# Moving the final sum-of-squares block of the second norm from ScalarE to VectorE at the end of the output projection

A Trainium2 kernel in raw Bass, reviewed for correctness before it was run.

## The reference

~~~python
import jax, jax.numpy as jnp
from jax import lax
import numpy as np
D_MODEL = 2048
BATCH = 1
SEQ = 512
DEPTH = 1
GRID_W = 64
CTX_LEN = 256
MLA_HEADS = 8
MLA_NOPE = 128
MLA_ROPE = 64
MLA_QK_DIM = MLA_NOPE + MLA_ROPE
MLA_V = 128
MLA_Q_RANK = 512
MLA_KV_RANK = 256
NA_HEADS = 8
NA_HEAD_DIM = 128
NA_KH = 8
NA_KW = 16
MLA_OUT = MLA_HEADS * MLA_V
NA_WIDTH = NA_HEADS * NA_HEAD_DIM
MIX_WIDTH = MLA_OUT + NA_WIDTH
IN_MLA = MLA_Q_RANK + MLA_KV_RANK + MLA_ROPE
IN_WIDTH = IN_MLA + 3 * NA_WIDTH
N_EXPERTS = 16
EC_CAPACITY_FACTOR = 2
D_EXPERT = 1024
ROPE_THETA = 10000.0
EPS = 1e-6
Q_BLOCK = 128
N_MOD = 6
MLA_SCALE = MLA_QK_DIM ** -0.5
NA_SCALE = NA_HEAD_DIM ** -0.5
kernel_name = "hybrid_mla_natten_ec_moe_dit"
def rms_norm(x, g):
    xf = x.astype(jnp.float32)
    y = xf * lax.rsqrt(jnp.mean(xf * xf, axis=-1, keepdims=True) + EPS)
    return (y * g.astype(jnp.float32)).astype(x.dtype)
def modulate(x, shift, scale):
    return x * (1 + scale) + shift
def axial_rope_tables(n_tokens):
    t = jnp.arange(n_tokens)
    row = (t // GRID_W).astype(jnp.float32)
    col = (t % GRID_W).astype(jnp.float32)
    n_freq = MLA_ROPE // 4
    inv = ROPE_THETA ** (-jnp.arange(n_freq, dtype=jnp.float32) / n_freq)
    ang = jnp.concatenate([row[:, None] * inv, col[:, None] * inv], axis=-1)
    return jnp.cos(ang), jnp.sin(ang)
def apply_rope(x, cos, sin):
    half = MLA_ROPE // 2
    c = cos[:, None, :].astype(x.dtype)
    s = sin[:, None, :].astype(x.dtype)
    x1, x2 = x[..., :half], x[..., half:]
    return jnp.concatenate([x1 * c - x2 * s, x1 * s + x2 * c], axis=-1)
def rope_tail(t, cos, sin):
    return jnp.concatenate([t[..., :MLA_NOPE], apply_rope(t[..., MLA_NOPE:], cos, sin)], axis=-1)
def mla_q(p, g_qa, w_qb, g_q, cos, sin):
    B, T, _ = p.shape
    cq = p[..., :MLA_Q_RANK]
    q = (rms_norm(cq, g_qa) @ w_qb).reshape(B, T, MLA_HEADS, MLA_QK_DIM)
    q = rms_norm(q, g_q)
    if cos is not None:
        q = rope_tail(q, cos, sin)
    return q
def mla_kv(p, g_kva, w_kvb, g_k, cos, sin):
    B, T, _ = p.shape
    ckv = p[..., MLA_Q_RANK:MLA_Q_RANK + MLA_KV_RANK]
    k_pe = p[..., MLA_Q_RANK + MLA_KV_RANK:IN_MLA]
    kv = (rms_norm(ckv, g_kva) @ w_kvb).reshape(B, T, MLA_HEADS, MLA_NOPE + MLA_V)
    k_nope, v = kv[..., :MLA_NOPE], kv[..., MLA_NOPE:]
    k_pe = jnp.broadcast_to(k_pe[:, :, None, :], (B, T, MLA_HEADS, MLA_ROPE))
    k = rms_norm(jnp.concatenate([k_nope, k_pe], axis=-1), g_k)
    if cos is not None:
        k = rope_tail(k, cos, sin)
    return k, v
def na_q(p, g_q):
    B, T, _ = p.shape
    q = p[..., IN_MLA:IN_MLA + NA_WIDTH].reshape(B, T, NA_HEADS, NA_HEAD_DIM)
    return rms_norm(q, g_q)
def na_kv(p, g_k):
    B, T, _ = p.shape
    k = p[..., IN_MLA + NA_WIDTH:IN_MLA + 2 * NA_WIDTH].reshape(B, T, NA_HEADS, NA_HEAD_DIM)
    v = p[..., IN_MLA + 2 * NA_WIDTH:IN_WIDTH].reshape(B, T, NA_HEADS, NA_HEAD_DIM)
    return rms_norm(k, g_k), v
def context_attn(q, k, v, scale):
    s = jnp.einsum('bqhd,bkhd->bhqk', q, k, preferred_element_type=jnp.float32) * scale
    p = jax.nn.softmax(s, axis=-1).astype(v.dtype)
    return jnp.einsum('bhqk,bkhd->bqhd', p, v)
def dense_attn_with_ctx(q, k, v, k_ctx, v_ctx, scale):
    B, T, H, Dk = q.shape
    Dv = v.shape[-1]
    nb = T // Q_BLOCK
    k_all = jnp.concatenate([k, k_ctx], axis=1)
    v_all = jnp.concatenate([v, v_ctx], axis=1)
    qb = q.reshape(B, nb, Q_BLOCK, H, Dk).transpose(1, 0, 2, 3, 4)
    def block(qi):
        s = jnp.einsum('bqhd,bkhd->bhqk', qi, k_all, preferred_element_type=jnp.float32) * scale
        p = jax.nn.softmax(s, axis=-1).astype(v_all.dtype)
        return jnp.einsum('bhqk,bkhd->bqhd', p, v_all)
    o = lax.map(block, qb)
    return o.transpose(1, 0, 2, 3, 4).reshape(B, T, H, Dv)
def neighbourhood_attn_with_ctx(q, k, v, k_ctx, v_ctx, rpb, rows):
    B, T, H, D = q.shape
    kh = min(NA_KH, rows)
    kw = NA_KW
    n_loc = kh * kw
    qg = q.reshape(B, rows, GRID_W, H, D)
    kg = k.reshape(B, rows, GRID_W, H, D)
    vg = v.reshape(B, rows, GRID_W, H, D)
    col = jnp.arange(GRID_W)
    col_start = jnp.clip(col - kw // 2, 0, GRID_W - kw)
    col_idx = col_start[:, None] + jnp.arange(kw)[None, :]
    col_off = col_idx - col[:, None] + (NA_KW - 1)
    def row_block(r):
        rs = jnp.clip(r - kh // 2, 0, rows - kh)
        qr = lax.dynamic_index_in_dim(qg, r, axis=1, keepdims=False)
        kband = lax.dynamic_slice_in_dim(kg, rs, kh, axis=1)
        vband = lax.dynamic_slice_in_dim(vg, rs, kh, axis=1)
        kwin = kband[:, :, col_idx]
        vwin = vband[:, :, col_idx]
        row_off = rs + jnp.arange(kh) - r + (NA_KH - 1)
        bias = rpb[:, row_off[None, :, None], col_off[:, None, :]]
        s_loc = jnp.einsum('bqhd,brqwhd->bhqrw', qr, kwin,
                           preferred_element_type=jnp.float32) * NA_SCALE
        s_loc = s_loc + bias[None].astype(jnp.float32)
        s_ctx = jnp.einsum('bqhd,bkhd->bhqk', qr, k_ctx,
                           preferred_element_type=jnp.float32) * NA_SCALE
        s = jnp.concatenate([s_loc.reshape(B, H, GRID_W, n_loc), s_ctx], axis=-1)
        p = jax.nn.softmax(s, axis=-1).astype(v.dtype)
        p_loc = p[..., :n_loc].reshape(B, H, GRID_W, kh, kw)
        p_ctx = p[..., n_loc:]
        return (jnp.einsum('bhqrw,brqwhd->bqhd', p_loc, vwin)
                + jnp.einsum('bhqk,bkhd->bqhd', p_ctx, v_ctx))
    o = lax.map(row_block, jnp.arange(rows))
    return o.transpose(1, 0, 2, 3, 4).reshape(B, T, H, D)
def merge_heads(o_mla, o_na, g_out_mla, g_out_na, w_out):
    B, T = o_mla.shape[:2]
    a = rms_norm(o_mla.reshape(B, T, MLA_OUT), g_out_mla)
    b = rms_norm(o_na.reshape(B, T, NA_WIDTH), g_out_na)
    return jnp.concatenate([a, b], axis=-1) @ w_out
def expert_choice_ffn(h, w_router, w_gate, w_up, w_down):
    B, T, D = h.shape
    cap = EC_CAPACITY_FACTOR * T // N_EXPERTS
    aff = jax.nn.softmax(jnp.einsum('btd,de->bte', h, w_router,
                                    preferred_element_type=jnp.float32), axis=-1)
    g, idx = lax.top_k(aff.transpose(0, 2, 1), cap)
    xs = jax.vmap(lambda hb, ib: hb[ib])(h, idx)
    a = jnp.einsum('becd,edf->becf', xs, w_gate)
    u = jnp.einsum('becd,edf->becf', xs, w_up)
    y = jnp.einsum('becf,efd->becd', jax.nn.silu(a) * u, w_down) * g[..., None].astype(h.dtype)
    return jax.vmap(lambda yb, ib: jnp.zeros((T, D), yb.dtype).at[ib.reshape(-1)].add(yb.reshape(-1, D)))(y, idx)
def setup_inputs(seed: int = 0) -> dict:
    key = jax.random.key(seed)
    ks = jax.random.split(key, 32)
    f32 = jnp.float32
    D = D_MODEL
    def nrm(k, shape, scale):
        return jax.random.normal(k, shape, f32) * scale
    def gain(k, shape):
        return 1.0 + 0.02 * jax.random.normal(k, shape, f32)
    return {
        "x": nrm(ks[0], (BATCH, SEQ, D), 1.0),
        "c": nrm(ks[1], (BATCH, D), 1.0),
        "ctx": nrm(ks[2], (BATCH, CTX_LEN, D), 1.0),
        "c_ctx": nrm(ks[3], (D,), 1.0),
        "w_mod": nrm(ks[4], (DEPTH, D, N_MOD * D), 0.5 * D ** -0.5),
        "b_mod": nrm(ks[5], (DEPTH, N_MOD * D), 0.01),
        "g_norm1": gain(ks[6], (DEPTH, D)),
        "w_in": nrm(ks[7], (DEPTH, D, IN_WIDTH), D ** -0.5),
        "g_qa": gain(ks[8], (DEPTH, MLA_Q_RANK)),
        "w_qb": nrm(ks[9], (DEPTH, MLA_Q_RANK, MLA_HEADS * MLA_QK_DIM), MLA_Q_RANK ** -0.5),
        "g_kva": gain(ks[10], (DEPTH, MLA_KV_RANK)),
        "w_kvb": nrm(ks[11], (DEPTH, MLA_KV_RANK, MLA_HEADS * (MLA_NOPE + MLA_V)), MLA_KV_RANK ** -0.5),
        "g_q_mla": gain(ks[12], (DEPTH, MLA_QK_DIM)),
        "g_k_mla": gain(ks[13], (DEPTH, MLA_QK_DIM)),
        "g_q_na": gain(ks[14], (DEPTH, NA_HEAD_DIM)),
        "g_k_na": gain(ks[15], (DEPTH, NA_HEAD_DIM)),
        "rpb_na": nrm(ks[16], (DEPTH, NA_HEADS, 2 * NA_KH - 1, 2 * NA_KW - 1), 0.1),
        "g_out_mla": gain(ks[17], (DEPTH, MLA_OUT)),
        "g_out_na": gain(ks[18], (DEPTH, NA_WIDTH)),
        "w_out": nrm(ks[19], (DEPTH, MIX_WIDTH, D), MIX_WIDTH ** -0.5),
        "g_norm2": gain(ks[20], (DEPTH, D)),
        "w_router": nrm(ks[21], (DEPTH, D, N_EXPERTS), D ** -0.5),
        "w_gate": nrm(ks[22], (DEPTH, N_EXPERTS, D, D_EXPERT), D ** -0.5),
        "w_up": nrm(ks[23], (DEPTH, N_EXPERTS, D, D_EXPERT), D ** -0.5),
        "w_down": nrm(ks[24], (DEPTH, N_EXPERTS, D_EXPERT, D), D_EXPERT ** -0.5),
    }
def reference(x, c, ctx, c_ctx, w_mod, b_mod, g_norm1, w_in, g_qa, w_qb, g_kva, w_kvb,
              g_q_mla, g_k_mla, g_q_na, g_k_na, rpb_na, g_out_mla, g_out_na, w_out,
              g_norm2, w_router, w_gate, w_up, w_down):
    B, T, D = x.shape
    rows = T // GRID_W
    cos, sin = axial_rope_tables(T)
    for l in range(DEPTH):
        last = l == DEPTH - 1
        mod_lat = (jax.nn.silu(c) @ w_mod[l] + b_mod[l]).reshape(B, N_MOD, 1, D)
        mod_ctx = (jax.nn.silu(c_ctx)[None] @ w_mod[l] + b_mod[l]).reshape(1, N_MOD, 1, D)
        h = modulate(rms_norm(x, g_norm1[l]), mod_lat[:, 0], mod_lat[:, 1])
        hc = modulate(rms_norm(ctx, g_norm1[l]), mod_ctx[:, 0], mod_ctx[:, 1])
        p_lat = h @ w_in[l]
        p_ctx = hc @ w_in[l]
        q_m = mla_q(p_lat, g_qa[l], w_qb[l], g_q_mla[l], cos, sin)
        k_m, v_m = mla_kv(p_lat, g_kva[l], w_kvb[l], g_k_mla[l], cos, sin)
        kc_m, vc_m = mla_kv(p_ctx, g_kva[l], w_kvb[l], g_k_mla[l], None, None)
        o_m = dense_attn_with_ctx(q_m, k_m, v_m, kc_m, vc_m, MLA_SCALE)
        q_n = na_q(p_lat, g_q_na[l])
        k_n, v_n = na_kv(p_lat, g_k_na[l])
        kc_n, vc_n = na_kv(p_ctx, g_k_na[l])
        o_n = neighbourhood_attn_with_ctx(q_n, k_n, v_n, kc_n, vc_n, rpb_na[l], rows)
        x = x + mod_lat[:, 2] * merge_heads(o_m, o_n, g_out_mla[l], g_out_na[l], w_out[l])
        if not last:
            oc_m = context_attn(mla_q(p_ctx, g_qa[l], w_qb[l], g_q_mla[l], None, None), kc_m, vc_m, MLA_SCALE)
            oc_n = context_attn(na_q(p_ctx, g_q_na[l]), kc_n, vc_n, NA_SCALE)
            ctx = ctx + mod_ctx[:, 2] * merge_heads(oc_m, oc_n, g_out_mla[l], g_out_na[l], w_out[l])
        h2 = modulate(rms_norm(x, g_norm2[l]), mod_lat[:, 3], mod_lat[:, 4])
        x = x + mod_lat[:, 5] * expert_choice_ffn(h2, w_router[l], w_gate[l], w_up[l], w_down[l])
        if not last:
            hc2 = modulate(rms_norm(ctx, g_norm2[l]), mod_ctx[:, 3], mod_ctx[:, 4])
            ctx = ctx + mod_ctx[:, 5] * expert_choice_ffn(hc2, w_router[l], w_gate[l], w_up[l], w_down[l])
    return x
_drawn_inputs = setup_inputs
def setup_inputs(seed=0):
    import zlib
    import numpy as np
    out = dict(_drawn_inputs(seed))
    spreads = {}
    factors = {'b_mod': 3.359,
     'g_norm1': 8.0,
     'g_qa': 8.0,
     'g_kva': 8.0,
     'g_q_mla': 8.0,
     'g_k_mla': 8.0,
     'g_q_na': 8.0,
     'g_k_na': 8.0,
     'rpb_na': 8.0,
     'g_out_mla': 8.0,
     'g_out_na': 8.0,
     'g_norm2': 8.0}
    for name, (base, spread) in spreads.items():
        noise = np.random.default_rng([zlib.crc32(name.encode()), seed]).standard_normal(out[name].shape)
        drawn = base * np.exp(spread * noise) if base else spread * noise
        out[name] = __import__('jax').numpy.asarray(drawn.astype(out[name].dtype))
    for name, factor in factors.items():
        out[name] = (out[name] * factor).astype(out[name].dtype)
    return out
~~~

## The kernel before

This version passed the check below.

Parts that the change does not touch are left out, as marked.

~~~python
from contextlib import ExitStack
import numpy as np
import concourse.bass as bass
from concourse import mybir
F32 = mybir.dt.float32
F32R = mybir.dt.float32r
U32 = mybir.dt.uint32
ALU = mybir.AluOpType
ACT = mybir.ActivationFunctionType
AX = mybir.AxisListType
P = 128
D = 2048
KD = D // P
SEQ = 512
CTX = 256
TOK = SEQ + CTX
LT = SEQ // P
AT = TOK // P
GRID_W = 64
ROWS = SEQ // GRID_W
HEADS = 8
NOPE = 128
ROPE = 64
QK = NOPE + ROPE
VD = 128
Q_RANK = 512
KV_RANK = 256
NA_D = 128
NA_KH = 8
NA_KW = 16
IN_MLA = Q_RANK + KV_RANK + ROPE
NA_W = HEADS * NA_D
N_EXP = 16
F_EXP = 1024
CAP = 2 * SEQ // N_EXP
EPS = 1e-6
MLA_SCALE = QK ** -0.5
NA_SCALE = NA_D ** -0.5
NB = 512
MODB = D // NB
NEG = -3.0e38
KF = F_EXP // P
PAIRS = N_EXP // 2
PRE = 9
RING = 6
WIDE = RING + 2
PIECES = KD + KF
KV_N = IN_MLA - Q_RANK
KEYS_2 = TOK // 2
QKV_N = Q_RANK // P * QK + KV_RANK // P * (NOPE + VD)
SLOT_AT = [4, 5, 0, 2, 6, 7, 1, 3, 8]
HALF = D // 2
assert ROWS == NA_KH and P % ROWS == 0
MOD_RING = 6
MOD_K = KD // (2 * MODB)
W_AHEAD = {0: 1, 2: 2, 4: 3}
HALO = NA_KW // 2 * ROWS
WIN = P + 2 * HALO
NA_KEYS = SEQ + 2 * HALO
NA_CHUNKS = NA_KEYS // P + CTX // P
UNITS = 2 * LT
KQ = 4
N_BLOCKS = 6
W_KV = 4
W_NA = 8
NW = W_NA + 4 * N_BLOCKS
# ... lines 67 to 73 left out
SLOTS = [(w, tile) for w in range(W_KV, NW) for tile in range(tiles_of(w))]
N_ACC = first_acc(NW - 1) + AT
Q_ACC = first_acc(W_NA)
K_ACC = first_acc(W_NA + 8)
V_ACC = first_acc(W_NA + 16)
LAST_OF = {t - LT: t for t in range(LT)}
# ... lines 80 to 82 left out
SLOT_OF = {n: s for s, n in LAST_OF.items()}
S_FROM, S_TO = -LT, len(SLOTS) + 5
ROTATE_LAG = 9
BLOCK_AT = [SLOTS.index((W_NA + 4 * b, 0)) for b in range(N_BLOCKS)]
# ... lines 87 to 101 left out
MODS = 16
MOD_OPS = MODS * KD
MOD_LAG = 4
MOD_FIRST, MOD_LAST = 4, BLOCK_AT[5] - 6
# ... lines 106 to 117 left out
MOD_AT = mod_schedule()
MOD_SLOT = {j: s for s, js in MOD_AT.items() for j in js}
# ... lines 120 to 125 left out
PROJ_A = {1: 1, 3: 4, 5: 7}
PROJ_B = {0: 0, 1: 2, 2: 3, 3: 5, 4: 6, 5: 8, 6: 9}
TURNS = {1: (0,), 2: (1, 2), 3: (3,), 4: (4, 5), 5: (6,), 6: (7, 8), 7: (9,)}
FIRST_A = {1: 0, 2: 2, 3: 4, 5: 7}
FIRST_B = {1: 1, 2: 3, 3: 5, 4: 6, 5: 8, 6: 9}
FIRST_TURNS = {2: (0, 1), 3: (2, 3), 4: (4, 5), 5: (6,), 6: (7, 8), 7: (9,)}
PREP = LT + AT
SPLITS = 4
PADS = 4
EARLY = HEADS - 1
def attention_plan():
# ... lines 137 to 168 left out
    plan += [("turn", h, last), ("out_turn", h, last - 1)] + rest[2:4]
    plan += [("pv", h, last), ("mix_low", h, last - 1)] + rest[4:]
    return plan + [("out_turn", h, last), ("mix_low", h, last)] + [(kind, 1, c) for c in range(SPLITS) for kind in ("split_hi", "split_lo")]
PLAN = attention_plan()
def first_prep(s):
# ... lines 174 to 183 left out
def out_plan():
    plan, rows = [], 0
    for n in range(8 * LT):
# ... lines 187 to 190 left out
        if n >= 7 * LT:
            before = n % LT - 1
            plan += [("x1_turn", MODB - 1, before)] * (before >= 0) + [("project_on", n // LT, n % LT)]
            plan += [("route", MODB - 1, before), ("soft", 0, before)] * (before >= 0) + [("project_end", n // LT, n % LT)]
    nb = MODB - 1
    return plan + [("x1_turn", nb, LT - 1), ("route", nb, LT - 1), ("soft", 0, LT - 1)]
OUT_PLAN = out_plan()
class Arena:
# ... lines 199 to 209 left out
def build_layer(nc, t, out):
    ctx = ExitStack()
    with ctx:
        def sb(name, shape, dt=F32):
            return ctx.enter_context(nc.sbuf_tensor(name, shape, dt))
        def ps(name, shape):
            return ctx.enter_context(nc.psum_tensor(name, shape, F32))
        def sem(name):
            return ctx.enter_context(nc.semaphore(name))
        def dram(name, shape):
            return nc.dram_tensor(name, shape, F32, kind="Internal").ap()
# ... lines 221 to 225 left out
        K = 256
# ... lines 227 to 281 left out
        gate1_b = arena.take(128 * K, D)
        gated = [arena.take((136 + 2 * i) * K, NB) for i in range(2)]
        x1T = [arena.take((140 + 2 * i) * K, 4, P) for i in range(2)]
        junk_d = arena.take(144 * K, NB)
        lgT = arena.take(146 * K, 2, P)
        x1 = arena.take(160 * K, LT, D)
        moe_w = [arena.take(16 * s * K, 4, F_EXP) for s in SLOT_AT]
        moe_wd = [arena.take(16 * s * K, 8, NB) for s in SLOT_AT]
# ... lines 290 to 353 left out
        o_ss = sb("o_ss", [P, UNITS, HEADS])
        e_ss = sb("e_ss", [P, LT, MODB])
        e_sum, e_ms, e_rs, e_inv = (st[:, a:a + 4] for a in (0, 4, 8, 20))
        r_mx, r_nmx, r_sum, r_inv = (st[:, a:a + 2] for a in (12, 14, 16, 18))
        SM = ps("SM", [P, 1024])
        SN = ps("SN", [P, 512])
        TM = ps("TM", [P, 1024])
        TN = ps("TN", [P, 512])
        MJ = ps("MJ", [P, 512])
        TR = ps("TR", [P, 512])
# ... lines 364 to 369 left out
        SM_KEYS = SM[:].rearrange("p (a b) -> p a b", b=NB)[:, :, 0:KEYS_2]
        MODBANK, RSTD_BANK = (POOL6[4], POOL6[5]), POOL6[3]
        AFF = [POOL6[0], POOL6[1]]
        LOGITS = [a[:, 256:256 + N_EXP] for a in AFF]
        M_JUNK = MJ[:, 256:256 + QK]
        O = (TM[:, 768:768 + VD], TN[:, 0:VD])
        OT = (TM[:, 896:896 + P], TN[:, P:2 * P])
# ... lines 377 to 408 left out
        xr_in, gate1_in, router_in = sem("xr_in"), sem("gate1_in"), sem("router_in")
        y_full, y_free, x1_add = sem("y_full"), sem("y_free"), sem("x1_add")
        route_set, lb_full, lb_set = sem("route_set"), sem("lb_full"), sem("lb_set")
        xt_full, xt_free, lg_part, lg_take, lg_full = (sem(n) for n in ("xt_full", "xt_free", "lg_part", "lg_take", "lg_full"))
        e_sqd, e_sumd, e_msd, e_rsd = (sem(n) for n in ("e_sqd", "e_sumd", "e_msd", "e_rsd"))
        lg_step, lg_exp, lg_rec, lg_aff, at_full, at_free = (
            sem(n) for n in ("lg_step", "lg_exp", "lg_rec", "lg_aff", "at_full", "at_free"))
# ... lines 416 to 441 left out
        def by_tokens(d, tile, cols):
            n = P // ROWS
            return d.rearrange("(r c) n -> c r n", c=GRID_W)[n * tile:n * tile + n, :, cols]
        def x1_block(nb, tile):
            return x1_d[nb // 2][tile * P:(tile + 1) * P, nb % 2 * NB:nb % 2 * NB + NB]
        def moe_slot(n):
            return n if n < PRE else n - PRE if n < PRE + WIDE else (n - PRE - WIDE) % RING
# ... lines 449 to 454 left out
        def _(sp):
# ... lines 456 to 549 left out
            sp.wait_ge(o_free, UNITS * HEADS)
            sp.dma_start(x1[:], t["tokens"].rearrange("(t p) n -> p t n", p=P)).then_inc(xr_in, 16)
            def moe_load(n):
                sp.dma_start(moe_row[moe_slot(n)], moe_piece(n // PIECES, n % PIECES)).then_inc(moe_in[moe_slot(n)], 16)
            for p in range(2, 2 * MODB):
                sp.wait_ge(y_full, LT * (p - 1))
                load_w_out(p)
                if p >= 3 and p % 2:
                    nb = p // 2 - 1
                    cols = slice(nb * NB, (nb + 1) * NB)
                    sp.wait_ge(x1_add, LT * (2 * nb + 2))
                    sp.wait_ge(wo_in[p % 2], 16 * (p // 2 + 1))
                    for tile in range(LT):
                        sp.dma_start(x1_block(nb, tile), x1[:, tile, cols]).then_inc(x1_out, 16)
            sp.wait_ge(y_full, LT * (2 * MODB - 1))
            for n in range(4):
                moe_load(n)
            sp.wait_ge(y_full, LT * 2 * MODB)
            for n in range(4, PRE - 1):
                moe_load(n)
            sp.wait_ge(x1_add, LT * 2 * MODB)
            sp.wait_ge(lg_part, LT * MODB)
            moe_load(PRE - 1)
# ... lines 573 to 585 left out
        def _(pe):
# ... lines 587 to 595 left out
            def mod_columns(pos):
# ... lines 597 to 603 left out
                mm.then_inc(ma_col, 1)
            def three_passes(dst, k, tile, w, j, n, first, last):
                rows = slice(tile * P, (tile + 1) * P)
                cols = slice(j * n, (j + 1) * n)
                pe.matmul(dst, h_hi[:, k, rows], w_hi[w % 2][:, cols], start=first, stop=False)
                pe.matmul(dst, h_hi[:, k, rows], w_lo[w % 3][:, cols], start=False, stop=False)
                return pe.matmul(dst, h_lo[:, k, rows], w_hi[w % 2][:, cols], start=False, stop=last)
            def qa_step(k):
                kq, j = k // 4, k % 4
# ... lines 613 to 819 left out
            for kind, h, i in PLAN:
# ... lines 821 to 835 left out
                elif kind == "out_turn":
                    turn_out(h, i)
            def turn_x1(nb, tile):
                r = LT * nb + tile
                pe.wait_ge(x1_add, LT * (2 * nb + 1) + tile + 1)
                if r:
                    pe.wait_ge(xt_free, r)
                else:
                    pe.wait_ge(y_free, 2)
                for i in range(4):
                    k = 4 * nb + i
                    mm = pe.transpose(TR[:, i * P:(i + 1) * P], x1[:, tile, k * P:(k + 1) * P], ident[:])
                mm.then_inc(xt_full, 1)
            def route(nb, tile):
                r = LT * nb + tile
                pe.wait_ge(xt_free, r + 1)
                if r == 0:
                    pe.wait_ge(lb_set, 2)
                for i in range(4):
                    k = 4 * nb + i
                    mm = pe.matmul(MJ[32 * i:32 * i + N_EXP, tile * P:(tile + 1) * P], w_route[:, k, :], x1T[r % 2][:, i, :],
                                   start=(r == 0), stop=(nb == MODB - 1), skip_group_check=True)
                mm.then_inc(lg_part, 1)
            def join_logits(tile):
# ... lines 860 to 928 left out
            def gather_first(k):
# ... lines 930 to 940 left out
                for tile in range(LT):
                    mm = pe.matmul((TR, MJ)[k % 2][:, 0:P], x1[:, tile, k * P:(k + 1) * P], member[:, tile, :],
                                   start=(tile == 0), stop=(tile == LT - 1))
                mm.then_inc(xt2_full, 1)
            def gather(pair, q):
# ... lines 946 to 960 left out
                for i in range(4):
                    k = 4 * q + i
                    for tile in range(LT):
                        mm = pe.matmul(dst[:, i * P:(i + 1) * P], x1[:, tile, k * P:(k + 1) * P], member[:, tile, :],
                                       start=(tile == 0), stop=(tile == LT - 1))
                mm.then_inc(xt2_full, 1)
# ... lines 967 to 997 left out
            GU = [SM[:, 0:512], SM[:, 512:1024], TM[:, 0:512], TM[:, 512:1024]]
# ... lines 999 to 1071 left out
        def _(sc):
# ... lines 1073 to 1101 left out
            def squares(n):
# ... lines 1103 to 1114 left out
                else:
                    for i in range(4):
                        last = sc.activation(junk_b[:, i * P:(i + 1) * P], bank(n)[:, i * P:(i + 1) * P], ACT.Square,
                                             accum_out=n_ss[:, 4 * (n % 2) + i:4 * (n % 2) + i + 1])
                    last.then_inc(ss_done, 1)
            def take_v(n):
                j = n - Q_ACC
# ... lines 1122 to 1127 left out
            def turned(n):
                sc.wait_ge(tq_full, n + 1)
                if n < LT:
                    for i in range(4):
                        last = sc.activation(cqT[:, i, n * P:(n + 1) * P], TR[:, i * P:(i + 1) * P], ACT.Copy, scale=gqa[:, i:i + 1])
                    last.then_inc(tq_free, 1)
                elif n < Q_ACC:
                    tile = n - LT
                    for i in range(2):
                        last = sc.activation(ckvT[:, i, tile * P:(tile + 1) * P], TR[:, i * P:(i + 1) * P], ACT.Copy, scale=gkva[:, i:i + 1])
                    last.then_inc(tq_free, 1)
                else:
                    j = n - Q_ACC
# ... lines 1141 to 1214 left out
                    sc.wait_ge(ot_full, n - 1)
                sc.activation(o_sb[:, n % 2, :], O[group], ACT.Copy, scale=one).then_inc(o_set, 1)
                sc.wait_ge(o_set, n + 1)
                if n:
                    sc.wait_ge(o_free, n)
                sc.activation(junk_c, o_sb[:, n % 2, :], ACT.Square,
                              accum_out=o_ss[:, LT * group + tile, h:h + 1]).then_inc(o_free, 1)
            def high_out(h, u):
                n, tile = UNITS * h + u, u // 2
                k = (u % 2) * HEADS + h
                sc.wait_ge(ot_full, n + 1)
                sc.activation(mix_hi[:, k, tile * P:(tile + 1) * P], OT[u % 2], ACT.Copy, scale=gout[:, k:k + 1]).then_inc(mix_high, 1)
            def high_w_out(p, c):
                two = slice(2 * c, 2 * c + 2)
                if c == 0:
                    sc.wait_ge(wo_in[p % 2], 16 * (p // 2 + 1))
                    if p >= 2:
                        sc.wait_ge(y_full, LT * (p - 1))
                sc.activation(wo_hi[p % 2][:, two, :], wo_raw[p % 2][:, two, :], ACT.Copy).then_inc(wo_high, 1)
            for kind, h, i in PLAN:
                if kind == "proj":
                    square_prep(h, i)
                elif kind == "exp":
                    softmax_exp(h, i)
                elif kind == "turn":
                    take_turned(h, i)
                elif kind == "pv":
                    take_out(h, i)
                elif kind == "out_turn":
                    high_out(h, i)
                elif kind == "split_hi":
                    high_w_out(h, i)
            def router_exp(tile):
                one = slice(tile % 2, tile % 2 + 1)
                sc.wait_ge(lg_step, 3 * tile + 3)
                sc.activation(probs_r[:, tile, 0:N_EXP], logits[:, tile, :], ACT.Exp, bias=r_nmx[:, one],
                              accum_out=r_sum[:, one]).then_inc(lg_exp, 1)
            def take_x1(nb, tile):
                r = LT * nb + tile
                sc.wait_ge(xt_full, r + 1)
                if r >= 2:
                    sc.wait_ge(lg_part, r - 1)
                sc.copy(x1T[r % 2], TR[:].rearrange("p (a b) -> p a b", b=P)).then_inc(xt_free, 1)
                if nb == MODB - 1 and tile:
                    router_exp(tile - 1)
                if r:
                    sc.wait_ge(e_sqd, r)
                sc.activation(junk_d, x1[:, tile, nb * NB:(nb + 1) * NB], ACT.Square,
                              accum_out=e_ss[:, tile, nb:nb + 1]).then_inc(e_sqd, 1)
            for kind, a, tile in OUT_PLAN:
                if kind == "project" and tile == 1 and 1 <= a < 2 * MODB - 1:
                    for c in range(SPLITS):
                        high_w_out(a + 1, c)
                elif kind == "x1_turn":
                    take_x1(a, tile)
                if (kind, a) == ("route", MODB - 1):
                    sc.wait_ge(x1_add, LT * (2 * MODB - 1) + tile + 1)
                    sc.dma_start(x1_block(MODB - 1, tile), x1[:, tile, D - NB:D]).then_inc(x1_out, 16)
            router_exp(LT - 1)
            sc.wait_ge(x1_out, 16 * LT * MODB)
            for tile in range(LT):
                sc.wait_ge(e_rsd, 2 * tile + 1)
                sc.activation(x1[:, tile, :], x1[:, tile, :], ACT.Copy, scale=e_rs[:, tile:tile + 1]).then_inc(x1_scaled, 1)
            sc.wait_ge(rows_0_in, 16)
            sc.activation(rows_0, rows_0, ACT.Copy, scale=rows_rs[0]).then_inc(rows_set, 1)
            def high_rows(pair, b):
                sc.wait_ge(y_done, 4 * pair + b + 1)
                sc.copy(y_hi[b % 2], y_sb[b % 2]).then_inc(y_high, 1)
            for pair in range(PAIRS):
                if pair:
                    high_rows(pair - 1, 3)
                if pair == 0:
                    sc.wait_ge(rows_1_in, 32)
                    sc.activation(rows_1, rows_1, ACT.Copy, scale=rows_rs[1]).then_inc(rows_set, 1)
                sc.wait_ge(mt_full, pair + 1)
                sc.copy(memberT, MJ[:]).then_inc(mt_set, 1)
                sc.wait_ge(moe_used, PIECES * pair + KD)
                if pair:
                    sc.wait_ge(at2_full, 2 * pair)
                for b in range(2):
                    sc.activation(act[:, b * NB:(b + 1) * NB], SM[:, b * NB:(b + 1) * NB], ACT.Silu).then_inc(silu_done, 1)
                for b in range(3):
                    high_rows(pair, b)
            high_rows(PAIRS - 1, 3)
        @block.gpsimd
        def _(po):
            po.memset(ones[:], 1.0).then_inc(filled, 1)
            po.memset(halves[:], -0.5).then_inc(filled, 1)
            po.memset(csil[:], 0.0).then_inc(filled, 1)
            po.memset(brow[:], 0.0).then_inc(filled, 1)
            po.wait_ge(filled, 2)
# ... lines 1306 to 1309 left out
            def rotate(dst, rows, tile, scratch, done, n0, twice=False):
# ... lines 1311 to 1316 left out
                if twice:
                    turned, crossed = (a.unsqueeze(1).broadcast_to([P, 2, ROPE]) for a in (turned, crossed))
                return po.tensor_tensor(dst, turned, crossed, ALU.add)
            def roots(n):
                po.wait_ge(ss_done, n + 1)
# ... lines 1322 to 1324 left out
                if n < LT:
                    po.tensor_scalar(qa_ms[:, one], qa_ss[:, one], 1.0 / Q_RANK, EPS, ALU.mult, ALU.add).then_inc(ms_done, 1)
                    po.wait_ge(ms_done, n + 1)
                    root(qa_ms[:, one], qa_rstd[:, one], rs_done)
                elif n < Q_ACC:
                    c, tile = 2 * (n % 2), n - LT
                    po.tensor_scalar(kpe_eps[:, tile:tile + 1], b_ss[:, c + 1:c + 2], 1.0 / QK, EPS, ALU.mult, ALU.add)
                    po.tensor_scalar(b_ms[:, one], b_ss[:, c:c + 1], 1.0 / KV_RANK, EPS, ALU.mult, ALU.add).then_inc(ms_done, 1)
                    po.wait_ge(ms_done, n + 1)
                    root(b_ms[:, one], b_rstd[:, one], rs_done)
                else:
                    four = slice(4 * (n % 2), 4 * (n % 2) + 4)
                    po.tensor_scalar(n_ms[:, four], n_ss[:, four], 1.0 / NA_D, EPS, ALU.mult, ALU.add).then_inc(ms_done, 1)
                    po.wait_ge(ms_done, n + 1)
                    root(n_ms[:, four], n_rs[:, four], rs_done, 4)
# ... lines 1340 to 1344 left out
            def root_prep(g, i):
                m = PREP * g + i
                po.wait_ge(mj_squared, m + 1)
                if i < LT:
                    one = slice(4 * (g % 2) + i, 4 * (g % 2) + i + 1)
                    po.tensor_scalar(q_ms[:, one], q_ss[:, one], 1.0 / QK, EPS, ALU.mult, ALU.add).then_inc(m_msd, 1)
                    po.wait_ge(m_msd, m + 1)
                    root(q_ms[:, one], q_rs[:, one], m_rsd)
# ... lines 1353 to 1361 left out
                else:
                    one = slice(i % 2, i % 2 + 1)
                    if g or i >= LT + 2:
                        po.wait_ge(m_nrmd, AT * g + max(i - LT - 1, 0))
                    po.tensor_scalar(k_ms[:, one], k_ss[:, one], 1.0 / QK, kpe_eps[:, i - LT:i - LT + 1], ALU.mult, ALU.add).then_inc(m_msd, 1)
                    po.wait_ge(m_msd, m + 1)
                    root(k_ms[:, one], k_rs[:, one], m_rsd)
# ... lines 1369 to 1396 left out
            po.wait_ge(g_sum, 1)
            po.tensor_scalar(g_ms, g_ss, 1.0 / (HEADS * VD), EPS, ALU.mult, ALU.add).then_inc(g_rsd, 1)
            po.wait_ge(g_rsd, 1)
            root(g_ms, g_rs, g_rsd, 2 * LT)
            for tile in range(LT):
                one = slice(tile, tile + 1)
                po.wait_ge(e_sumd, tile + 1)
                po.tensor_scalar(e_ms[:, one], e_sum[:, one], 1.0 / D, EPS, ALU.mult, ALU.add).then_inc(e_msd, 1)
                po.wait_ge(e_msd, tile + 1)
                root(e_ms[:, one], e_rs[:, one], e_rsd)
# ... lines 1407 to 1416 left out
        def _(ve):
            ve.wait_ge(c_step, 1)
            ve.tensor_scalar(cexp[:], cexp[:], 1.0, None, ALU.add).then_inc(c_step, 1)
            ve.wait_ge(c_step, 2)
            ve.reciprocal(cexp[:], cexp[:]).then_inc(c_step, 1)
# ... lines 1422 to 1424 left out
            for k in range(1, KD):
                ve.wait_ge(x_sq, k + 1)
                if k >= 2:
                    ve.wait_ge(x_add, k - 1)
                ve.tensor_tensor(sqsum, sqsum, sq[k % 2], ALU.add).then_inc(x_add, 1)
            def take_mod(pos):
                ve.wait_ge(ma_used, 4 * pos + 4)
# ... lines 1432 to 1434 left out
            def mod_columns(pos):
                two = slice(MOD_K * pos, MOD_K * pos + MOD_K)
                ve.wait_ge(ma_col, pos + 1)
                ve.tensor_tensor(modcol.rearrange("p (s k) c -> p s k c", s=2)[:, :, two, :],
                                 MJ[:, 0:8].rearrange("p (s k c) -> p s k c", s=2, k=MOD_K),
                                 bcol.rearrange("p (s k) -> p s k", s=2)[:, :, two].unsqueeze(3).broadcast_to([P, 2, MOD_K, 2]),
                                 ALU.add).then_inc(ma_free, 1)
            def low(w):
                ve.wait_ge(w_high, w + 1)
# ... lines 1444 to 1450 left out
            ve.wait_ge(ss_step, 3)
            ve.tensor_scalar(x_ms, MJ[:, 8:8 + AT], 1.0 / D, EPS, ALU.mult, ALU.add).then_inc(ss_step, 1)
            ve.wait_ge(ss_step, 5)
            for tile in range(AT):
# ... lines 1455 to 1457 left out
            HALVES = ((0, SEQ), (SEQ, TOK))
# ... lines 1459 to 1462 left out
            def low_part(pos, c, i):
                k, (lo, hi) = MOD_K * pos + i, HALVES[c]
                ve.wait_ge(hi_set, 4 * pos + 2 * c + i + 1)
                ve.scalar_tensor_tensor(h_lo[:, k, lo:hi], xT[:, k, lo:hi], modcol[:, k, c:c + 1], h_hi[:, k, lo:hi].bitcast(F32),
                                        ALU.add, ALU.subtract).then_inc(lo_set, 1)
            for pos in range(2 * MODB):
                two = slice(MOD_K * pos, MOD_K * pos + MOD_K)
# ... lines 1470 to 1473 left out
                ve.scalar_tensor_tensor(mul1[:, two, :], modcol[:, scale, :], 1.0, g1[:, two].unsqueeze(2).broadcast_to([P, MOD_K, 2]),
                                        ALU.add, ALU.mult).then_inc(mul_set, 1)
                ve.wait_ge(mul_set, pos + 1)
                if pos == 0:
# ... lines 1478 to 1510 left out
            def mod_op(j):
# ... lines 1512 to 1516 left out
                if k == 0:
                    if mb >= 2:
                        ve.wait_ge(mc_full, mb - 1)
                    if mod_is_row(mb):
                        ve.wait_ge(brow_in, 16 * (mod_rows_before(mb) + 1))
                        ve.scalar_tensor_tensor(acc, row, c, brow[:], ALU.mult, ALU.add).then_inc(mod_step, 1)
                    else:
                        ve.tensor_scalar(acc, row, c, None, ALU.mult).then_inc(mod_step, 1)
                else:
                    ve.wait_ge(mod_step, j)
                    ve.scalar_tensor_tensor(acc, row, c, acc, ALU.mult, ALU.add).then_inc(mod_step, 1)
            def take_combined(mb):
                ve.wait_ge(mc_full, mb + 1)
# ... lines 1530 to 1533 left out
                else:
                    four = slice(4 * (mb - MODB), 4 * (mb - MODB) + 4)
                    ve.tensor_tensor(modcol2[:, four], MJ[:, 0:8:2], bcol2[:, four], ALU.add).then_inc(mc_free, 1)
            def take_prep(g, i):
                m = PREP * g + i
# ... lines 1539 to 1588 left out
            def row_max(h, u):
# ... lines 1590 to 1599 left out
                else:
# ... lines 1601 to 1603 left out
                    ve.tensor_tensor_reduce(biased[:, 0:WIN], SN[:, 0:WIN], bias_w[h % 2][:, tile, :], 1.0, NEG,
                                            ALU.add, ALU.max, mx[:, 1:2]).then_inc(mx_part, 1)
                    ve.tensor_scalar(biased[:, WIN:WIN + CTX], SN[:, WIN:WIN + CTX], 1.0, None, ALU.mult, ALU.max,
                                     accum_out=mx2[:, 1:2]).then_inc(mx_part, 1)
# ... lines 1608 to 1649 left out
            ve.wait_ge(o_free, UNITS * HEADS)
            ve.tensor_reduce(g_ss, o_ss[:], AX.X, ALU.add).then_inc(g_sum, 1)
            ve.wait_ge(m_rope, LT * HEADS)
            ve.scalar_tensor_tensor(mul2[:], modcol2[:, KD:2 * KD], 1.0, g2[:], ALU.add, ALU.mult).then_inc(route_set, 1)
            ve.wait_ge(route_set, 1)
            ve.wait_ge(router_in, 32)
            ve.tensor_tensor(w_route, w_router, mul2[:].unsqueeze(2).broadcast_to([P, KD, N_EXP]), ALU.mult).then_inc(route_set, 1)
            ve.wait_ge(gate1_in, 16)
            ve.wait_ge(xr_in, 16)
            ve.wait_ge(g_rsd, 2)
            def residual(p, tile):
                n, group, nb = LT * p + tile, p % 2, p // 2
                cols = slice(nb * NB, (nb + 1) * NB)
                ve.wait_ge(y_full, n + 1)
                if n >= 2:
                    ve.wait_ge(x1_add, n - 1)
                ve.scalar_tensor_tensor(gated[n % 2], y_bank(n), g_rs[:, LT * group + tile:LT * group + tile + 1], gate1_b[:, cols],
                                        ALU.mult, ALU.mult).then_inc(y_free, 1)
                ve.wait_ge(y_free, n + 1)
                if n >= LT:
                    ve.wait_ge(x1_add, n - LT + 1)
                ve.tensor_tensor(x1[:, tile, cols], x1[:, tile, cols], gated[n % 2], ALU.add).then_inc(x1_add, 1)
            def take_logits(tile):
                ve.wait_ge(lg_part, LT * (MODB - 1) + tile + 1)
                if tile >= 2:
                    ve.wait_ge(lg_full, tile - 1)
                ve.tensor_copy(lgT[:, tile % 2, :], MJ[:, tile * P:(tile + 1) * P]).then_inc(lg_take, 1)
            def soft(tile):
                a = tile % 2
                one = slice(a, a + 1)
                ve.wait_ge(e_rsd, 2 * tile + 1)
                ve.wait_ge(lg_full, tile + 1)
                ve.scalar_tensor_tensor(logits[:, tile, :], LOGITS[a], e_rs[:, tile:tile + 1], lbias[:],
                                        ALU.mult, ALU.add).then_inc(lg_step, 1)
                ve.wait_ge(lg_step, 3 * tile + 1)
                ve.tensor_reduce(r_mx[:, one], logits[:, tile, :], AX.X, ALU.max).then_inc(lg_step, 1)
                ve.wait_ge(lg_step, 3 * tile + 2)
                ve.tensor_scalar(r_nmx[:, one], r_mx[:, one], -1.0, None, ALU.mult).then_inc(lg_step, 1)
            def soft_end(tile):
                a = tile % 2
                one, p = slice(a, a + 1), probs_r[:, tile, 0:N_EXP]
                ve.wait_ge(lg_exp, tile + 1)
                ve.reciprocal(r_inv[:, one], r_sum[:, one]).then_inc(lg_rec, 1)
                ve.wait_ge(lg_rec, tile + 1)
                ve.tensor_scalar(p, p, r_inv[:, one], None, ALU.mult).then_inc(lg_aff, 1)
            def take_aff(tile):
                n = P // ROWS
                ve.wait_ge(at_full, tile + 1)
                dst = affT[0:N_EXP, :].rearrange("e (r c) -> e c r", c=GRID_W)[:, n * tile:n * tile + n, :]
                ve.tensor_copy(dst, AFF[tile % 2][0:N_EXP, 0:P].rearrange("e (c r) -> e c r", r=ROWS)).then_inc(at_free, 1)
            def square_sum(tile):
                ve.wait_ge(e_sqd, LT * (MODB - 1) + tile + 1)
                ve.tensor_reduce(e_sum[:, tile:tile + 1], e_ss[:, tile, :], AX.X, ALU.add).then_inc(e_sumd, 1)
            for kind, a, tile in OUT_PLAN:
                if kind == ("project" if a < 2 * MODB - 1 else "project_end"):
                    residual(a, tile)
                    if (a, tile) == (1, 0):
                        ve.wait_ge(lb_full, 1)
                        ve.tensor_copy(lbrow[:], MJ[0:1, 128:128 + N_EXP]).then_inc(lb_set, 1)
                    if (a, tile) == (1, 1):
                        ve.wait_ge(lb_full, 2)
                        ve.tensor_copy(lbias[:], MJ[:, 160:160 + N_EXP]).then_inc(lb_set, 1)
                    if tile in (1, 2) and 1 <= a < 2 * MODB - 1:
                        for c in (2 * tile - 2, 2 * tile - 1):
                            low_w_out(a + 1, c)
                    if a == 2 * MODB - 1 and tile >= 1:
                        if tile == 1:
                            ve.wait_ge(lb_set, 2)
                        soft(tile - 1)
                elif kind == "route" and a == MODB - 1:
                    take_logits(tile)
                    square_sum(tile)
                    if tile >= 1:
                        soft_end(tile - 1)
                    if tile >= 2:
                        take_aff(tile - 2)
            soft(LT - 1)
            take_aff(LT - 2)
            soft_end(LT - 1)
            take_aff(LT - 1)
            ve.wait_ge(at_free, LT)
            scores_e = affT[0:N_EXP, :]
            for r in range(CAP // 8):
                eight = slice(8 * r, 8 * r + 8)
                if r:
                    ve.wait_ge(top_step, 2 * r)
                ve.max(topv[:, eight], scores_e).then_inc(top_step, 1)
                ve.wait_ge(top_step, 2 * r + 1)
                ve.match_replace(scores_e, topv[:, eight], scores_e, -1.0).then_inc(top_step, 1)
            ve.wait_ge(top_step, 2 * CAP // 8)
            ve.tensor_scalar(picked.rearrange("e (c r) -> e c r", r=ROWS), scores_e.rearrange("e (r c) -> e c r", c=GRID_W), -1.0, None,
                             ALU.is_equal).then_inc(pick_set, 1)
            ve.wait_ge(pick_full, 1)
            ve.tensor_copy(picked_t[:], SN[:, 0:LT * N_EXP].rearrange("p (a b) -> p a b", b=N_EXP)).then_inc(pick_set, 1)
            ve.wait_ge(pick_full, 2)
            ve.wait_ge(pick_set, 2)
            ve.tensor_tensor(slot_t[:], TN[:, 0:LT * N_EXP].rearrange("p (a b) -> p a b", b=N_EXP), picked_t[:],
                             ALU.mult).then_inc(pick_set, 1)
            ve.wait_ge(pick_set, 3)
            def members(pair):
                if pair:
                    ve.wait_ge(ix_full, pair)
                    ve.wait_ge(mt_full, pair)
                ve.tensor_tensor(member.rearrange("p t (e s) -> p t e s", s=CAP),
                                 slot_no.unsqueeze(1).unsqueeze(1).broadcast_to([P, LT, 2, CAP]),
                                 slot_t[:, :, 2 * pair:2 * pair + 2].unsqueeze(3).broadcast_to([P, LT, 2, CAP]),
                                 ALU.is_equal).then_inc(member_set, 1)
            def members_ahead():
                ve.wait_ge(e_rsd, 2 * LT)
                ve.tensor_copy(token_no[:, :, 1], e_rs).then_inc(idx_set, 1)
                ve.tensor_tensor(member_1.rearrange("p t (e s) -> p t e s", s=CAP),
                                 slot_no.unsqueeze(1).unsqueeze(1).broadcast_to([P, LT, 2, CAP]),
                                 slot_t[:, :, 2:4].unsqueeze(3).broadcast_to([P, LT, 2, CAP]),
                                 ALU.is_equal).then_inc(member_set, 1)
            def take_index(pair):
                ve.wait_ge(idx_full, pair + 1)
                ve.tensor_copy(rows_rs[pair], SN[:, 1:2])
                ve.tensor_copy(rows_idx[pair], SN[:, 0:1]).then_inc(idx_set, 1)
            def take_first(k):
                ve.wait_ge(xt2_full, k + 1)
                ve.tensor_scalar(xsT[:, k, :], (TR, MJ)[k % 2][:, 0:P], mul2[:, k:k + 1], shift2[:, k:k + 1],
                                 ALU.mult, ALU.add).then_inc(xt2_free, 1)
            def take_xsT(pair, q):
                ve.wait_ge(xt2_full, KD + 4 * (pair - 1) + q + 1)
                src = (TR, MJ)[q % 2]
                for i in range(4):
                    k = 4 * q + i
                    ve.tensor_scalar(xsT[:, k, :], src[:, i * P:(i + 1) * P], mul2[:, k:k + 1], shift2[:, k:k + 1],
                                     ALU.mult, ALU.add).then_inc(xt2_free, 1)
            def take_rows(pair):
                ve.wait_ge(ix_full, pair + 1)
# ... lines 1781 to 1791 left out
            def accumulate(pair, b, lo, hi):
                cols = slice(b * NB, (b + 1) * NB)
                for tile in range(lo, hi):
# ... lines 1795 to 1797 left out
                    if pair == 0:
                        if m == 0:
                            ve.wait_ge(x1_scaled, LT)
                            ve.wait_ge(e_rsd, 2 * LT)
                        ve.scalar_tensor_tensor(dst, x1[:, tile, cols], e_inv[:, tile:tile + 1], src, ALU.mult, ALU.add).then_inc(acc_done, 1)
                    else:
                        ve.wait_ge(acc_done, m - 15)
                        ve.tensor_tensor(dst, dst, src, ALU.add).then_inc(acc_done, 1)
            members(0)
            take_first(0)
# ... lines 1808 to 1857 left out
CONST_SIZES = (("ident", P), ("cos2", LT * ROPE), ("sin2", LT * ROPE), ("sel", N_EXP), ("g1", KD), ("g2", KD), ("gqa", Q_RANK // P),
               ("gkva", KV_RANK // P), ("gq_b", QK), ("gkt_b", ROPE), ("gk_nope", 1), ("gqn", 1), ("gkn", 1), ("gout", KD),
               ("bcol", 2 * KD), ("bcol2", 2 * KD), ("slot_no", CAP), ("token_no", 2 * LT))
CONSTS = sum(n for _, n in CONST_SIZES)
CONST_AT = {}
for _name, _n in CONST_SIZES:
    CONST_AT[_name] = (sum(n for _, n in CONST_SIZES[:len(CONST_AT)]), _n)
COLUMN_ORDER = np.arange(SEQ).reshape(ROWS, GRID_W).T.reshape(-1)
def shape_constants():
# ... lines 1867 to 1874 left out
    return {
# ... lines 1876 to 1879 left out
        "slot_no": np.tile(np.arange(1, CAP + 1, dtype=np.float32), (P, 1)),
# ... lines 1881 to 1900 left out
def laid_out(inputs):
# ... lines 1902 to 1906 left out
    consts = shape_constants() | {
        "g1": columns(g["g_norm1"]), "g2": columns(g["g_norm2"]), "gqa": columns(g["g_qa"]), "gkva": columns(g["g_kva"]),
        "gq_b": np.tile(g["g_q_mla"], (P, 1)), "gkt_b": np.tile(g["g_k_mla"][NOPE:], (P, 1)),
# ... lines 1910 to 1937 left out
def kernel(**inputs):
# ... lines 1939 to 1942 left out
    t = {k: nc.dram_tensor(f"in_{k}", a.shape, mybir.dt.from_np(a.dtype), kind="ExternalInput").ap() for k, a in arrays.items()}
    out = nc.dram_tensor("out_x", (1, SEQ, D), F32, kind="ExternalOutput").ap()
# ... lines 1945 to 1948 left out
~~~

## The change

The second RMS norm needs a sum of squares for every token tile and every 512-column block of `x1`, and ScalarE took all sixteen with a `Square` activation. The last one, tile 3 of block 3, sits on the tail path into the router, behind the PSUM copy and `router_exp(2)` on ScalarE. The change lets VectorE compute that block with `tensor_tensor_reduce` right after its own last `residual`, using `gated[1]` as throwaway output. It then runs `square_sum(3)` at once, so the last reciprocal root and the final `soft` can start earlier.

~~~diff
--- before.py
+++ after.py
@@ -1256,8 +1256,10 @@
                     sc.wait_ge(lg_part, r - 1)
                 sc.copy(x1T[r % 2], TR[:].rearrange("p (a b) -> p a b", b=P)).then_inc(xt_free, 1)
                 if nb == MODB - 1 and tile:
                     router_exp(tile - 1)
+                if (nb, tile) == (MODB - 1, LT - 1):
+                    return
                 if r:
                     sc.wait_ge(e_sqd, r)
                 sc.activation(junk_d, x1[:, tile, nb * NB:(nb + 1) * NB], ACT.Square,
                               accum_out=e_ss[:, tile, nb:nb + 1]).then_inc(e_sqd, 1)
@@ -1696,8 +1698,13 @@
                 n = P // ROWS
                 ve.wait_ge(at_full, tile + 1)
                 dst = affT[0:N_EXP, :].rearrange("e (r c) -> e c r", c=GRID_W)[:, n * tile:n * tile + n, :]
                 ve.tensor_copy(dst, AFF[tile % 2][0:N_EXP, 0:P].rearrange("e (c r) -> e c r", r=ROWS)).then_inc(at_free, 1)
+            def last_squares():
+                last = x1[:, LT - 1, D - NB:D]
+                ve.wait_ge(x1_add, LT * 2 * MODB)
+                ve.tensor_tensor_reduce(gated[1], last, last, 1.0, 0.0, ALU.mult, ALU.add,
+                                        e_ss[:, LT - 1, MODB - 1:MODB]).then_inc(e_sqd, 1)
             def square_sum(tile):
                 ve.wait_ge(e_sqd, LT * (MODB - 1) + tile + 1)
                 ve.tensor_reduce(e_sum[:, tile:tile + 1], e_ss[:, tile, :], AX.X, ALU.add).then_inc(e_sumd, 1)
             for kind, a, tile in OUT_PLAN:
@@ -1711,15 +1718,19 @@
                         ve.tensor_copy(lbias[:], MJ[:, 160:160 + N_EXP]).then_inc(lb_set, 1)
                     if tile in (1, 2) and 1 <= a < 2 * MODB - 1:
                         for c in (2 * tile - 2, 2 * tile - 1):
                             low_w_out(a + 1, c)
+                    if (a, tile) == (2 * MODB - 1, LT - 1):
+                        last_squares()
+                        square_sum(tile)
                     if a == 2 * MODB - 1 and tile >= 1:
                         if tile == 1:
                             ve.wait_ge(lb_set, 2)
                         soft(tile - 1)
                 elif kind == "route" and a == MODB - 1:
                     take_logits(tile)
-                    square_sum(tile)
+                    if tile < LT - 1:
+                        square_sum(tile)
                     if tile >= 1:
                         soft_end(tile - 1)
                     if tile >= 2:
                         take_aff(tile - 2)
~~~

## The check

The check is the build for the chip, then a run in the instruction-level simulator with its race detector on. The run must end, and the outputs must be finite and agree with the reference within bounds. The ways it can end:

A. it passes
B. a data race: two accesses to the same memory (SBUF, PSUM or DRAM) that nothing orders, a PSUM bank conflict among them
C. a semaphore race: a wait that different increments can meet, or an increment or clear that is not ordered with a wait and can change what the wait sees
D. deadlock or hang: instructions wait on each other for ever, whether the build finds the cycle, the simulator stops, or the run times out
E. NaN or inf turns up in an output or on the way
F. wrong values: finite, but they differ from the reference by more than the check allows
G. a read of memory that was never written or still holds another tile's data, or an access out of bounds
H. the build refuses the kernel: no space, an operand or instruction that the hardware rules do not allow, or a check of the builder such as low-precision accumulation
I. the chip stops the program with an error

## The review, before the run

Order on VectorE for the last group, from `out_plan`:
- `route` (3,2): `take_logits(2)`, `square_sum(2)`, `soft_end(1)`, `take_aff(0)`.
- `project_end` (7,3): `residual(7,3)`, `last_squares()`, `square_sum(3)`, `soft(2)`.
- `route` (3,3): `take_logits(3)`, `soft_end(2)`, `take_aff(1)`.

**Semaphore e_sqd.** ScalarE now gives 15 increments (r = 0..14) and VectorE gives the 16th. `square_sum(2)` waits for 12+2+1 = 15 before `last_squares` runs, so the two sources are ordered. ScalarE's own waits stop at 14. `square_sum(3)` waits for 16, and that count includes its own engine's reduce. Safe.

**Deadlock.** `last_squares` waits for x1_add 32, which `residual(7,3)` produces just before it. `square_sum(3)` needs ScalarE's 15th square, which VectorE has already seen. `router_exp(2)` wants lg_step 9, which `soft(2)` produces without needing anything later from ScalarE. `soft(2)` wants e_rsd 5, and GpSimd still takes tiles in order as e_sumd goes 3, then 4. Safe.

**x1 tile 3.** The reduce reads columns 1536..2047 after x1_add 32. The output DMA and the PE transposes only read them. ScalarE's in-place scale of tile 3 waits for e_rsd 7, which follows e_sumd 4 and so follows the reduce. Safe.

**e_ss[:, 3, 3].** It is written once and read after e_sqd 16. Argument order matches the existing `tensor_tensor_reduce` in `row_max`, and the seed 0.0 with `ALU.add` is right. The fp32 sum is fine numerically.

**gated[1] within VectorE.** n = 31 uses `gated[1]`. Its reader is the add that raises x1_add to 32, and `last_squares` waits for that. Safe.

**gated[1] against the MoE weight load.** This is the place that deserves the least trust. `gated[1]` is `arena.take(138 * K, NB)`. With K = 256 and NB = 512 it covers 138K to 140K.

`SLOT_AT[8]` is 8, so weight slot 8 starts at 128K and holds 4 × 1024 floats, ending at 144K. It covers `gate1_b` (128–136K), both `gated` buffers (136–140K) and both `x1T` buffers (140–144K). `junk_d`, the former scratch for these squares, begins at 144K and lies just outside.

SP fills that slot with `moe_load(PRE - 1)`, where `moe_slot(8)` is 8, behind two waits:
- `sp.wait_ge(x1_add, LT * 2 * MODB)`, which is 32. It used to mean that `gate1_b` and `gated` were finished with.
- `sp.wait_ge(lg_part, LT * MODB)`, which is 16. It means that `x1T` has been read.

The new reduce writes `gated[1]` after x1_add reaches 32, so the first wait no longer covers the buffer.

The second wait does not cover it either. lg_part 16 comes from `route(3,3)`, which needs xt_free 16. That comes from ScalarE's `sc.copy(x1T[...])`, which needs xt_full 16, from `turn_x1(3,3)`, which needs x1_add 32. ScalarE issues that copy before `router_exp(2)`, so its wait on lg_step does not join the chain.

What VectorE signals between the reduce and `take_logits(3)` is e_sqd, e_sumd and lg_step. None of them feeds this path. `take_logits(3)` itself waits for lg_part 16, so it cannot come before that count.

Two branches therefore leave x1_add = 32 and never meet. One is VectorE writing 512 floats per partition into 138–140K. The other is an SP DMA writing expert weights over the same bytes. If the reduce landed late, squares would sit inside a weight piece. In practice the reduce probably finishes first, because the other branch passes through transposes, a copy, matmuls and DMA start-up. Output values would then likely be correct, but only timing makes them so, and a race detector that follows semaphore order should report the write-write pair.

Writing to `junk_d` after e_sqd 15, or making SP wait for e_sqd 16, would restore the order.

Chances: A 11%, B 80%, C 3%, D 2%, E 0.5%, F 1.5%, G 1%, H 1%, I 0%.

Forecast: B.

## The result

The version failed with a data race.

~~~text
RaceCondition: Single-core race (core 0)
WRITE(arena) without proper synchronization with prior op WRITE(arena) which is DVE instruction #1294, but this WRITE is only synchronized with DVE instructions through #1293. The current op is SDMA packets on HWDGE queue of SP (qSPDynamicHW) engines 0,1,2,3,4,5,6,7,8,9,10,11,12,13,14,15 (#244 on engine 0).
Prior Instruction I-15529 : DVE TENSOR_TENSOR_REDUCE wait:S[x1_add]>=32 out=[dt.float32@arena_set+35328:[[49664, 128], [1, 512]], dt.float32@e_ss_set+15:[[16, 128], [1, 1]]] in=[dt.float32@arena_set+48640:[[49664, 128], [1, 512]], dt.float32@arena_set+48640:[[49664, 128], [1, 512]], 0, 1] isa_opcode=174 verify=True op_name=TENSOR_TENSOR_REDUCE rd1_en=True subdim=0 shape=CustomDveShape.TTSS imm2=0.0 row=2 perf_max=0 stateful=False 
Current Instruction I-496 :  SP DMACopy wait:S[lg_part]>=16 out=[dt.float32@arena_set+32768:[[49664, 128], [1, 4096]]] in=[dt.float32@in_w_gate_up_set+4194304:[[4096, 128], [1, 4096]]] queue=qSPDynamicHW mode=Copy oob_is_err=True cce_op=AluOpType.bypass single_packet=False ant_dge_precooked=True  update:S[moe_in8]+=16
~~~

## The repair

A later version passed the same check. Against the failing version:

~~~diff
--- before.py
+++ after.py
@@ -1696,19 +1696,20 @@
                 ve.tensor_scalar(p, p, r_inv[:, one], None, ALU.mult).then_inc(lg_aff, 1)
             def take_aff(tile):
                 n = P // ROWS
                 ve.wait_ge(at_full, tile + 1)
                 dst = affT[0:N_EXP, :].rearrange("e (r c) -> e c r", c=GRID_W)[:, n * tile:n * tile + n, :]
                 ve.tensor_copy(dst, AFF[tile % 2][0:N_EXP, 0:P].rearrange("e (c r) -> e c r", r=ROWS)).then_inc(at_free, 1)
             def last_squares():
                 last = x1[:, LT - 1, D - NB:D]
                 ve.wait_ge(x1_add, LT * 2 * MODB)
-                ve.tensor_tensor_reduce(gated[1], last, last, 1.0, 0.0, ALU.mult, ALU.add,
+                ve.wait_ge(e_sqd, LT * MODB - 1)
+                ve.tensor_tensor_reduce(junk_d, last, last, 1.0, 0.0, ALU.mult, ALU.add,
                                         e_ss[:, LT - 1, MODB - 1:MODB]).then_inc(e_sqd, 1)
             def square_sum(tile):
                 ve.wait_ge(e_sqd, LT * (MODB - 1) + tile + 1)
                 ve.tensor_reduce(e_sum[:, tile:tile + 1], e_ss[:, tile, :], AX.X, ALU.add).then_inc(e_sumd, 1)
             for kind, a, tile in OUT_PLAN:
                 if kind == ("project" if a < 2 * MODB - 1 else "project_end"):
                     residual(a, tile)
                     if (a, tile) == (1, 0):
                         ve.wait_ge(lb_full, 1)
~~~

## Why

The fault lies in the scratch output that `last_squares` was given: `ve.tensor_tensor_reduce(gated[1], last, last, 1.0, 0.0, ALU.mult, ALU.add,`. That buffer lies inside a weight slot that SP is about to fill, and nothing that SP waits for before that load is ordered after the reduce.

The message's on-chip offsets count float32 elements within a partition, and they name both sides:
- `gated[1]` is `arena.take((136 + 2 * i) * K, NB)` with i = 1, so it starts at 138 × 256 = 35328 and ends at 35840. The reduce is printed as writing `arena_set+35328`.
- Its input `arena_set+48640` is 160 × 256 + 3 × 2048 + 1536, which is tile 3, block 3 of `x1`. Its sum goes to `e_ss_set+15`, which is 3 × 4 + 3.
- The DMA writes 4096 elements from `arena_set+32768`, which is 16 × 8 × 256. That is slot 8, and it ends at 36864. Its source offset 4194304 is 8 × 128 × 4096, piece 8, and it updates `moe_in8`. It is `moe_load(PRE - 1)`.

The interval 35328 to 35840 lies wholly inside 32768 to 36864.

SP issues that load after `sp.wait_ge(x1_add, LT * 2 * MODB)`, which is 32, and `sp.wait_ge(lg_part, LT * MODB)`, which is 16. Before the change, count 32 of x1_add meant that the last reader of `gated` had finished. The 32nd increment comes from the add of `residual(7, 3)`. The reduce itself waits for that same count, so it comes after the event that releases the buffer.

The lg_part wait does not help. Count 16 comes from `route(3, 3)`, which needs ScalarE's copy into `x1T`, which needs `turn_x1(3, 3)`, which needs x1_add 32. No step on that path waits for anything VectorE signals after the add.

The reduce raises only e_sqd, which SP does not wait for here. This fits "only synchronized with DVE instructions through #1293" against a reduce numbered #1294. Taking #1293 to be the residual add is an inference from code order.

In the repair, replacing `gated[1]` with `junk_d` removes the race. `junk_d` starts at 144 × 256 = 36864, exactly where slot 8 ends, and no entry of `SLOT_AT` exceeds 8. The weight load and the reduce now touch disjoint bytes, so this is a cure and not a way of quieting the checker.

The other line, `ve.wait_ge(e_sqd, LT * MODB - 1)`, waits for 15. It concerns the new buffer: ScalarE's squares also write `junk_d`, and the 15th is the last one left there.

In the code as shown, VectorE has already waited for 15 in `square_sum(2)`, whose wait is 12 + 2 + 1. The added wait therefore seems to state an order that plan order already gives. Dropping it was not run.

The evidence does not settle whether any output value was wrong, because the run stopped at the race. It also does not show how far apart in time the two writes fell.

## On a chip

It could do harm: nothing orders the two writes, so a late reduce would leave squares inside a piece of expert weights; this rests on the code and on the Trainium skill's "Trainium Architecture — The Big Picture", which says engines run independently and synchronise only through semaphores. The DMA must first wait for transposes, a copy, matmuls and its own start-up, so the reduce would probably finish first, but no chip run is shown.

## The review in hindsight

The forecast was right, and so was the place. The deciding step was to turn the arena offsets into intervals and set the new scratch buffer against weight slot 8, and then to ask what each of SP's two waits still proves: "The new reduce writes `gated[1]` after x1_add reaches 32, so the first wait no longer covers the buffer." The review did not stop there. It traced lg_part 16 back through `route`, the ScalarE copy and `turn_x1` to the same x1_add count, which showed two branches that never meet. It also noted that likely timing would hide the overlap from the output values, so a race and not wrong numbers was the first failure to expect. Its first suggested fix, `junk_d` after e_sqd 15, is what the repair did. No real flaw shows in it.

## What to carry to other kernels

When an instruction borrows a dead buffer as scratch, find every wait elsewhere that treats that buffer as released, and check that the released count comes after the new write. A semaphore that marked the buffer's last use stops doing so once a later use is added behind the same count. In an overlaid arena, work out the element ranges of the scratch and of each later tenant. A second wait helps only if the count it waits for cannot be reached before the new instruction completes, so follow its chain back to its source.
